# A change to a kernel

A Trainium2 kernel in Tile. Each change is traced through the code before it is run; then its result is given, and at the end why.

## The inputs

From the reference program:

~~~python
D_MODEL = 1024
BATCH = 1
SEQ = 512
DEPTH = 2
MEM_TOKENS = 256
N_BRANCH = 4
BRANCH_DIM = 512
CONV_DIM = 512
CONV_WIDTH = 3
DSA_HEADS = 8
DSA_HEAD_DIM = 64
IDX_HEADS = 8
IDX_DIM = 64
TOPK_MAX = 256
Q_BLOCK = 128
HG_HEADS = 4
HG_DK = 128
HG_DV = 128
HG_CHUNK = 64
MEM_HEADS = 4
MEM_HEAD_DIM = 128
ROPE_THETA = 500000.0
ROT_DIM = DSA_HEAD_DIM // 4
FFN_DIM = ((8 * D_MODEL // 3 + 255) // 256) * 256
EPS = 1e-6
SPLIT_SIZES = (CONV_DIM, CONV_DIM, CONV_DIM,
               DSA_HEADS * DSA_HEAD_DIM, DSA_HEAD_DIM, DSA_HEAD_DIM,
               IDX_HEADS * IDX_DIM, IDX_DIM, IDX_HEADS,
               HG_HEADS * HG_DK, HG_HEADS * HG_DK, HG_HEADS * HG_DV, HG_HEADS * HG_DV,
               MEM_HEADS * MEM_HEAD_DIM,
               N_BRANCH * D_MODEL)
IN_COLS = sum(SPLIT_SIZES)
kernel_name = 'hybrid_gated_conv_dsa_hgrn2_mem'
_drawn_inputs = setup_inputs
def setup_inputs(seed: int = 0) -> dict:
    key = jax.random.key(seed)
    ks = jax.random.split(key, 20)
    f32 = jnp.float32
    def nrm(k, shape, scale):
        return jax.random.normal(k, shape, f32) * scale
    def gain(k, shape):
        return 1.0 + 0.02 * jax.random.normal(k, shape, f32)
    return {
        'x': nrm(ks[0], (BATCH, SEQ, D_MODEL), 1.0),
        'mem': nrm(ks[1], (BATCH, MEM_TOKENS, D_MODEL), 1.0),
        'positions': jnp.broadcast_to(jnp.arange(SEQ, dtype=jnp.int32), (BATCH, SEQ)),
        'norm_mix': gain(ks[2], (DEPTH, D_MODEL)),
        'w_in': nrm(ks[3], (DEPTH, D_MODEL, IN_COLS), D_MODEL ** -0.5),
        'conv_w': nrm(ks[4], (DEPTH, CONV_WIDTH, CONV_DIM), CONV_WIDTH ** -0.5),
        'dsa_q_norm': gain(ks[5], (DEPTH, DSA_HEAD_DIM)),
        'dsa_k_norm': gain(ks[6], (DEPTH, DSA_HEAD_DIM)),
        'hgrn_lower_bounds': nrm(ks[7], (DEPTH, HG_HEADS * HG_DK), 0.5),
        'hgrn_out_norm': gain(ks[8], (DEPTH, HG_DV)),
        'mem_norm': gain(ks[9], (D_MODEL,)),
        'mem_w_kv': nrm(ks[10], (DEPTH, D_MODEL, 2 * MEM_HEADS * MEM_HEAD_DIM), D_MODEL ** -0.5),
        'mem_q_norm': gain(ks[11], (DEPTH, MEM_HEAD_DIM)),
        'mem_k_norm': gain(ks[12], (DEPTH, MEM_HEAD_DIM)),
        'w_lift': nrm(ks[13], (DEPTH, N_BRANCH, BRANCH_DIM, D_MODEL), BRANCH_DIM ** -0.5),
        'w_out': nrm(ks[14], (DEPTH, D_MODEL, D_MODEL), D_MODEL ** -0.5),
        'norm_ffn': gain(ks[15], (DEPTH, D_MODEL)),
        'ffn_w_up': nrm(ks[16], (DEPTH, D_MODEL, 2 * FFN_DIM), D_MODEL ** -0.5),
        'ffn_w_down': nrm(ks[17], (DEPTH, FFN_DIM, D_MODEL), FFN_DIM ** -0.5),
    }
def setup_inputs(seed=0):
    import zlib
    import numpy as np
    out = dict(_drawn_inputs(seed))
    spreads = {}
    factors = {'dsa_q_norm': 8.0,
     'dsa_k_norm': 8.0,
     'hgrn_lower_bounds': 4.192,
     'hgrn_out_norm': 5.98,
     'mem_norm': 8.0,
     'mem_q_norm': 8.0,
     'mem_k_norm': 8.0,
     'norm_ffn': 2.704}
    for name, (base, spread) in spreads.items():
        noise = np.random.default_rng([zlib.crc32(name.encode()), seed]).standard_normal(out[name].shape)
        drawn = base * np.exp(spread * noise) if base else spread * noise
        out[name] = __import__('jax').numpy.asarray(drawn.astype(out[name].dtype))
    for name, factor in factors.items():
        out[name] = (out[name] * factor).astype(out[name].dtype)
    return out
~~~

## The kernel

This version passes the check below. Parts that the changes do not touch are left out, as marked.

~~~python
import math
from contextlib import ExitStack
from itertools import chain, cycle
import numpy as np
import concourse.bass as bass
import concourse.tile as tile
from concourse import mybir
from concourse.masks import make_identity
from concourse._compat import with_exitstack
F32 = mybir.dt.float32
F32R = mybir.dt.float32r
I32 = mybir.dt.int32
# ... lines 13 to 17 left out
P = 128
S = 512
NT = S // P
D = 1024
KD = D // P
DEPTH = 2
MEM = 256
HD = 64
ROT = 16
# ... lines 27 to 37 left out
AHEAD = 3000
# ... lines 39 to 41 left out
AT_BUFS = 2
# ... lines 43 to 46 left out
W_BUFS, RAW_BUFS, G_BUFS, PT_BUFS, PR_BUFS = 4, 3, 4, 2, 5
# ... lines 48 to 60 left out
def hybrid_trunk(ctx: ExitStack, tc: tile.TileContext, x, mem, positions, norm_mix, w_in, conv_w,
# ... lines 62 to 65 left out
    consts = ctx.enter_context(tc.tile_pool(name="consts", bufs=1))
    start = ctx.enter_context(ExitStack())
    state = ctx.enter_context(tc.tile_pool(name="state", bufs=1))
    wpool = ctx.enter_context(tc.tile_pool(name="weights", bufs=2))
    psx = ctx.enter_context(ExitStack())
    bank = {}
    def mixer_banks():
        psx.close()
        pm = psx.enter_context(tc.tile_pool(name="pmm", bufs=MM_BUFS, space=PSUM, reuse_waits="tile"))
        pa = psx.enter_context(tc.tile_pool(name="pat", bufs=2, space=PSUM, reuse_waits="tile"))
        bank.update(mm=lambda: pm.tile([P, 512], F32, name="mm"),
                    at=lambda: pa.tile([P, 512], F32, name="at", bufs=AT_BUFS),
# ... lines 78 to 86 left out
    sp = start.enter_context(tc.tile_pool(name="start", bufs=1))
# ... lines 88 to 92 left out
    def A(dst, src, func, **kw):
        names = tables.get(func, ())
        name = table["set"] if table["set"] in names else next(iter(names), None)
        if name is not None and name != table["set"]:
            load = act.preload_act_table_set(name)
            for u in table["users"]:
                tc.add_manual_dep(load.ins, u.name, order, reason="table set")
            table.update(set=name, load=load.ins, users=[])
        i = act.activation(dst, src, func, **kw)
        if name is not None:
            tc.add_manual_dep(i.ins, table["load"].name, order, reason="table set")
            table["users"].append(i.ins)
        return i
    def mm_ps():
        return bank["mm"]()
    def at_ps():
        return bank["at"]()
# ... lines 110 to 114 left out
    ident = consts.tile([P, P], F32, name="ident")
    make_identity(nc, ident)
    ones_d = consts.tile([P, P], F32, name="ones_d")
    dve.memset(ones_d, 1.0 / D)
# ... lines 119 to 126 left out
    neg = consts.tile([P, 1], F32, name="neg")
    dve.memset(neg, NONC)
    causal_bias = consts.tile([P, P], F32, name="causal_bias")
    dve.memset(causal_bias, 0.0)
    pool.affine_select(causal_bias, causal_bias, pattern=[[-1, P]], compare_op=OP.is_ge, fill=OFF,
                       base=0, channel_multiplier=1)
    future = consts.tile([P, P], U8, name="future")
    dve.tensor_scalar(future, causal_bias, 0.0, None, op0=OP.is_lt)
    tri_f = sp.tile([P, P], F32, name="tri_f")
    dve.memset(tri_f, 1.0)
    pool.affine_select(tri_f, tri_f, pattern=[[1, P]], compare_op=OP.is_ge, fill=0.0, base=0,
                       channel_multiplier=-1)
    tri = consts.tile([P, P], U8, name="tri")
    dve.tensor_copy(tri, tri_f)
    ps = tr_ps()
    for _ in range(WARM):
        pe.matmul(ps[:, :P], ones_d, ones_d, start=True, stop=True)
    rows_m = sp.tile([KD, P], F32, name="rows_m")
    rows = sp.tile([P, P], F32, name="rows")
    n_rows = 70
# ... lines 147 to 155 stand in the diff
                    (32, conv_w.rearrange("l w (c p) -> (l w c) p", p=P)),
                    (56, hgrn_lower_bounds.rearrange("l (c p) -> (l c) p", p=P)),
                    (64, hgrn_out_norm), (66, mem_q_norm), (68, mem_k_norm)):
        (nc.scalar if lo < 56 else nc.gpsimd).dma_start(rows[lo:lo + src.shape[0], :], src)
    prm_m = consts.tile([P, KD], F32, name="prm_m")
    prm = consts.tile([P, n_rows], F32, name="prm")
    first = {}
    def parameters(dst, src, n):
        ps = at_ps()
        pe.transpose(ps[:, :n], src[:n, :], ident[:n, :n])
        return A(dst, ps[:, :n], AF.Copy)
    def behind(i, *names):
        for n in names:
            tc.add_manual_dep(i.ins, first[n].ins.name, order, reason="first work")
    def g_mix(l, c):
        return prm[:, l * KD + c:l * KD + c + 1]
    def g_ffn(l, c):
        return prm[:, 16 + l * KD + c:16 + l * KD + c + 1]
    def g_mem(c):
        return prm_m[:, c:c + 1]
    def g_conv(l, w, c):
        i = 32 + (l * 3 + w) * 4 + c
        return prm[:, i:i + 1]
    def col(i):
        return prm[:, i:i + 1]
    gq_b, gk_b = [], []
    for l in range(DEPTH):
        a = sp.tile([P, HD], F32, name=f"gq_raw{l}")
        nc.gpsimd.dma_start(a, bass.AP(tensor=dsa_q_norm.tensor, offset=dsa_q_norm.offset + l * HD,
# ... lines 185 to 189 left out
        nc.gpsimd.dma_start(b, bass.AP(tensor=dsa_k_norm.tensor, offset=dsa_k_norm.offset + l * HD,
                                       ap=[[0, P], [1, HD]]))
        gk_b.append(b)
    def rstd(dst, ms, y, a):
        A(y, ms, AF.Ln, bias=eps[:, 0:1])
        A(y, y, AF.Exp, scale=-0.5, bias=half[:, 0:1])
        i = A(a, y, AF.Square, scale=2.0)
        dve.scalar_tensor_tensor(a, ms, EPS, a, op0=OP.add, op1=OP.mult)
        dve.scalar_tensor_tensor(dst, a, 3.0, y, op0=OP.subtract, op1=OP.mult, reverse0=True)
        return i
    def rstd_into(dst, ms, scratch, n):
        rstd(dst, ms, scratch(n), scratch(n))
    def small(n, name="small", bufs=12):
        return consts.tile([P, 8], F32, name=name, bufs=bufs)[:, :n]
    def sigmoid(dst, z, e):
        A(e, z, AF.Abs)
        A(e, e, AF.Exp, scale=-1.0)
        A(e, e, AF.Ln, bias=one[:, 0:1])
        dve.scalar_tensor_tensor(e, z, 0.0, e, op0=OP.min, op1=OP.subtract)
        A(dst, e, AF.Exp)
    class Chunk:
        def __init__(self, src, kt, n):
            self.kt, self.step = kt, min(kt, 1024 // n)
            raw = wpool.tile([P, 2048], F32, name="w_raw", bufs=RAW_BUFS)[:, :kt * n].rearrange("p (k n) -> p k n", n=n)
            halves = first.get("n", 0) < 2
            first["n"] = first.get("n", 0) + 1
# ... lines 216 to 221 stand in the diff
            self.parts = []
            for k in range(0, kt, self.step):
                e = min(kt, k + self.step)
                m = (e - k) * n
# ... lines 226 to 232 stand in the diff
        def at(self, k):
            hi, lo = self.parts[k // self.step][1:]
            return hi[:, k % self.step, :], lo[:, k % self.step, :]
        def tile(self, k, j):
            hi, lo = self.at(k)
            return hi[:, j * P:(j + 1) * P], lo[:, j * P:(j + 1) * P]
    def wchunk(src, kt, n):
        return Chunk(src, kt, n)
    def pair(a, k, s=slice(None)):
        return a[0][:, k, s], a[1][:, k, s]
    def features(w, a, js, k0=0, kt=None, pss=None):
        kt = w.kt if kt is None else kt
        pss = [mm_ps() for _ in js] if pss is None else pss
        for ks, _, _ in w.parts:
            for j, ps in zip(js, pss):
                for k in ks:
                    mm3(ps, w.tile(k, j), pair(a, k0 + k), k0 + k == 0, k0 + k == kt - 1)
        return pss
    def tokens(w, a, t, ps, k0=0, kt=None):
        kt = w.kt if kt is None else kt
        for k in range(k0, k0 + w.kt):
            mm3(ps, pair(a, k, slice(t * P, (t + 1) * P)), w.at(k - k0), k == 0, k == kt - 1)
    def mm3(ps, a, b, first, last, go_on=False):
        ah, al = a
# ... lines 257 to 263 stand in the diff
        return (state.tile([P, KD, S], F32R, name="h_hi", bufs=1),
                state.tile([P, KD, S], F32R, name="h_lo", bufs=1))
    def h_chunk(h, ssq, c, gain, xs):
        A(h[0][:, c, :], xs, AF.Copy, scale=gain)
        dve.scalar_tensor_tensor(h[1][:, c, :], xs, gain, f(h[0][:, c, :]), op0=OP.mult, op1=OP.subtract)
        if ssq is not None:
            square(ssq, c, xs)
    def like(a, b):
        return a.rearrange("p (a b) -> p a b", b=P) if len(b.shape) > len(a.shape) else a
    def square(ssq, c, xs):
        if c == 0:
            A(ssq, xs, AF.Square)
        else:
            sq = state.tile([P, S], F32, name="sq", bufs=2)
            A(like(sq, xs), xs, AF.Square)
            dve.tensor_add(ssq, ssq, sq)
    def new_ssq():
        return state.tile([P, S], F32, name="ssq", bufs=1)
    def scratch512(n):
        return state.tile([P, S], F32, name="sq", bufs=2)[:, :n]
    def norm_feature(ssq):
        ps = tr_ps()
        pe.matmul(ps, ones_d, ssq, start=True, stop=True)
# ... lines 287 to 290 left out
        ps = tr_ps()
# ... lines 292 to 296 left out
    def steps(*gens):
        gens = list(gens)
        while gens:
            for g in list(gens):
                if next(g, gens) is gens:
                    gens.remove(g)
# ... lines 303 to 306 left out
    def rope_tables():
# ... lines 308 to 310 left out
        ps = tr_ps()
        pe.transpose(ps[:, :NT], pos_f, ident[:NT, :NT])
# ... lines 313 to 322 left out
        def nearest(dst, src, scale):
            dve.tensor_scalar(dst, src, scale, None, op0=OP.mult)
            dve.tensor_scalar(dst, dst, 1.5 * 2.0 ** 23, None, op0=OP.add)
            dve.tensor_scalar(dst, dst, -1.5 * 2.0 ** 23, None, op0=OP.add)
        n, q, qa, y2, sn, cs, t1 = (tt(f"rope{i}") for i in range(7))
# ... lines 328 to 333 left out
        dve.scalar_tensor_tensor(qa, q, -1.0, q, op0=OP.mult, op1=OP.max)
        dve.tensor_mul(y2, r, r)
        for dst, top in ((sn, 9), (cs, 10)):
            dve.tensor_scalar(dst, y2, -1.0 / (top * (top - 1)), 1.0, op0=OP.mult, op1=OP.add)
            for k in range(top - 2, 1, -2):
                dve.tensor_mul(dst, dst, y2)
                dve.tensor_scalar(dst, dst, -1.0 / (k * (k - 1)), 1.0, op0=OP.mult, op1=OP.add)
        dve.tensor_mul(sn, sn, r)
        dve.tensor_scalar(n, qa, -1.0, 2.0, op0=OP.mult, op1=OP.add)
        dve.tensor_mul(q, q, n)
        dve.tensor_scalar(qa, qa, -1.0, 1.0, op0=OP.mult, op1=OP.add)
        for d, u, v, op in ((sin2, sn, cs, OP.add), (cos2, cs, sn, OP.subtract)):
            dve.tensor_mul(y2, u, qa)
            dve.tensor_mul(t1, v, q)
            dve.tensor_tensor(y2, y2, t1, op=op)
            for hf in range(2):
                dve.tensor_copy(d[:, :, hf * 8:hf * 8 + 8], y2.rearrange("p (a b) -> p a b", b=ROT // 2))
    h = new_h()
    mem_ss = small(2, name="mem_ss", bufs=1)
    mem_r = small(2, name="mem_r", bufs=1)
# ... lines 354 to 383 stand in the diff
        xin = sp.tile([P, NT, D], F32, name="xin")
        for hf in range(2):
            behind(nc.sync.dma_start(xin[:, 2 * hf:2 * hf + 2, :],
                                     x[0, hf * 2 * P:(hf + 1) * 2 * P, :].rearrange("(t p) d -> p t d", p=P)), "load")
            if hf == 0:
                yield
        xs = small(NT, "xs", 1)
# ... lines 391 to 397 stand in the diff
            ps = tr_ps()
            for t in range(NT):
                pe.transpose(ps[:, t * P:(t + 1) * P], xin[:, t, c * P:(c + 1) * P], ident)
            A(xc[:, c, :], ps, AF.Copy)
            h_chunk(h, None, c, g_mix(0, c), xc[:, c, :])
            if c % 2:
                nc.scalar.dma_start(x_dram[:, c - 1:c + 1, :], xc[:, c - 1:c + 1, :])
        yield
        ps = tr_ps()
        for t in range(NT):
            diag = sp.tile([P, P], F32, name="diag", bufs=2)
            dve.tensor_scalar(diag, ident, r_t[:, t:t + 1], float(P), op0=OP.mult, op1=OP.mult)
            pe.matmul(ps[:, t * P:(t + 1) * P], ones_h, diag, start=True, stop=True)
        A(r_b, ps, AF.Copy)
        norms.extend((r_t, r_b))
    def mem_kv(l):
        kv = sp.tile([P, 4, 2, 2, MEM], F32R, name="kv", bufs=1)
        for half in range(2):
            pss = [mm_ps() for _ in range(2)]
            for k0 in (0, 4):
                w = wchunk(mem_w_kv[l][k0 * P:(k0 + 4) * P, half * 512:(half + 1) * 512], 4, 512)
# ... lines 419 to 426 stand in the diff
                for t in range(2):
                    ps = pss[t].rearrange("p (h d) -> p h d", d=P)
                    hi, lo = (kv[:, :, 1, e, t * P:(t + 1) * P] for e in range(2))
                    with tc.high_priority(offset=AHEAD):
                        A(hi, ps, AF.Copy, scale=mem_r[:, t:t + 1])
                        dve.scalar_tensor_tensor(lo, ps, mem_r[:, t:t + 1], f(hi), op0=OP.mult, op1=OP.subtract)
            else:
                kus = [sp.tile([P, 4, P], F32, name="ku", bufs=2) for _ in range(2)]
                ms, r = small(8), small(8, "mk_r", 2)
                for t, ku in enumerate(kus):
                    with tc.high_priority(offset=AHEAD):
                        A(ku.rearrange("p a b -> p (a b)"), pss[t], AF.Copy)
                for t, ku in enumerate(kus):
                    sq = scratch512(S).rearrange("p (a b) -> p a b", b=P)
                    A(sq, ku, AF.Square, scale=P ** -0.5)
                    dve.tensor_reduce(ms[:, 4 * t:4 * t + 4], sq, axis=AX.X, op=OP.add)
                dve.tensor_mul(ms, ms, mem_r2)
                rstd_into(r, ms, small, 8)
                dve.tensor_mul(r, r, mem_r8)
                for t, ku in enumerate(kus):
                    dve.tensor_mul(ku, ku, r[:, 4 * t:4 * t + 4, None].to_broadcast([P, 4, P]))
                for q in range(2):
                    ps = tr_ps()
                    for j in range(2):
                        for t in range(2):
                            pe.transpose(ps[:, (2 * j + t) * P:(2 * j + t + 1) * P], kus[t][:, 2 * q + j, :], ident)
                    ps = ps.rearrange("p (a b) -> p a b", b=MEM)
                    hi, lo = (kv[:, 2 * q:2 * q + 2, 0, e, :] for e in range(2))
                    A(hi, ps, AF.Copy, scale=col(68 + l))
# ... lines 456 to 463 stand in the diff
    nllb = consts.tile([P, H4], F32, name="nllb")
    inv = consts.tile([P, H4], F32, name="inv")
    a0, a1 = prm[:, 56:60], prm[:, 60:64]
    mx, e0, e1, sm, z0 = (small(H4, name=f"lb{i}", bufs=1) for i in range(5))
    dve.tensor_max(mx, a0, a1)
    dve.tensor_sub(e0, a0, mx)
    dve.tensor_sub(e1, a1, mx)
    A(e0, e0, AF.Exp)
    A(e1, e1, AF.Exp)
    dve.tensor_add(sm, e0, e1)
    dve.reciprocal(sm, sm)
    dve.tensor_mul(e0, e0, sm)
    dve.tensor_mul(e1, e1, sm)
    dve.tensor_add(e1, e0, e1)
    dve.tensor_sub(e1, e1, e0)
    dve.tensor_scalar(mx, e1, 2.0 ** -60, None, op0=OP.max)
    A(mx, mx, AF.Ln)
    dve.tensor_scalar(z0, e1, 0.0, OFF, op0=OP.is_le, op1=OP.mult)
    dve.tensor_add(llb, mx, z0)
# ... lines 483 to 486 left out
    def mixer(l, h, norms, cm, cf):
# ... lines 488 to 498 left out
        def after(i, n, m):
            if n == 2 and m == 0:
                for j in (i.ins, table["load"]):
                    tc.add_manual_dep(j, marks["y"].ins.name, order, reason="recurrence's end first")
        def lift(n, y, merged, last=None):
            def gates(m):
                gw = wchunk(w_in[l][:, C_GATE + n * D + m * P:C_GATE + n * D + (m + 2) * P], KD, 256)
                gs = [gate_tile()[:, :S] for _ in range(2)]
                for g, ps in zip(gs, features(gw, h, (0, 1))):
                    with tc.high_priority(offset=AHEAD):
# ... lines 509 to 511 left out
                    else:
                        after(A(g, g, AF.Tanh, scale=0.5), n, m)
# ... lines 514 to 516 left out
            for m in range(0, KD, 2):
                if look:
                    gs, ahead = ahead, gates(m + 2) if m + 2 < KD else None
# ... lines 520 to 523 left out
                for i in range(2):
                    g, pl = gs[i], pls[i]
                    with tc.high_priority(offset=AHEAD):
# ... lines 527 to 533 left out
                    if last is not None:
                        last(m + i)
                yield
# ... lines 537 to 544 left out
        def script(steps, gens):
            for c in steps:
# ... lines 547 to 557 left out
        def conv_branch(y):
            for c2 in range(2):
                us = [gate_tile(), gate_tile()]
                w = wchunk(w_in[l][:, C_AX + c2 * 256:C_AX + (c2 + 1) * 256], KD, 256)
                for u, ps in zip(us, features(w, h, (0, 1))):
                    pool.memset(u[:, 0:2], 0.0)
                    with tc.high_priority(offset=AHEAD):
                        dve.tensor_mul(u[:, 2:], ps, r_b)
                yield
                w = wchunk(w_in[l][:, C_AC + c2 * 256:C_AC + (c2 + 1) * 256], KD, 256)
                for j, ps in enumerate(features(w, h, (0, 1))):
                    c, u = 2 * c2 + j, us[j]
                    v = gate_tile()[:, :S]
                    with tc.high_priority(offset=AHEAD):
                        dve.tensor_mul(v, ps, r_b)
                    dve.tensor_mul(u[:, 2:], u[:, 2:], v)
                    A(v, u[:, 0:S], AF.Copy, scale=g_conv(l, 0, c))
# ... lines 575 to 577 left out
                yield
                w = wchunk(w_in[l][:, C_AB + c2 * 256:C_AB + (c2 + 1) * 256], KD, 256)
                for j, ps in enumerate(features(w, h, (0, 1))):
                    c, u = 2 * c2 + j, us[j][:, 2:]
                    with tc.high_priority(offset=AHEAD):
                        dve.tensor_mul(u, u, ps)
                    A(y[0][:, c, :], u, AF.Copy)
                    dve.tensor_sub(y[1][:, c, :], u, f(y[0][:, c, :]))
                yield
        def mem_branch(mp, y_m):
            r2 = small(NT, "r2", 1)
            dve.tensor_mul(r2, r_t, r_t)
            for q in range(2):
                w = wchunk(w_in[l][:, C_MQ + q * 256:C_MQ + (q + 1) * 256], KD, 256)
                kvs = []
                for j in range(2):
                    k = mp.tile([P, 2, MEM], F32R, name="mk", bufs=2)
# ... lines 595 to 597 left out
                for j, pq in enumerate(features(w, h, (0, 1))):
# ... lines 599 to 601 left out
                    with tc.high_priority(offset=AHEAD):
                        A(qh, pq, AF.Copy, scale=col(66 + l))
                        A(sq, pq, AF.Square)
# ... lines 605 to 614 left out
                yield
                for j in range(2):
                    hh, rs, k = 2 * q + j, rss[j], kvs[j]
                    v = mp.tile([P, 2, MEM], F32R, name="mv", bufs=MV_BUFS)
                    nc.sync.dma_start(f(v), kv_dram[l][:, hh, 1])
                    for hf in range(2):
                        ps = at_ps()
                        for i in range(2):
                            s = slice((2 * hf + i) * P, (2 * hf + i + 1) * P)
                            mm3(ps[:, i * MEM:(i + 1) * MEM], (qgs[j][0][:, s], qgs[j][1][:, s]),
                                (k[:, 0, :], k[:, 1, :]), True, True)
                        mx, sm = small(2), small(2)
                        dve.tensor_reduce(mx, ps.rearrange("p (a b) -> p a b", b=MEM), axis=AX.X, op=OP.max,
                                          negate=True)
                        dve.tensor_mul(mx, mx, rs[:, 2 * hf:2 * hf + 2])
                        prs = []
                        for i in range(2):
                            p = mp.tile([P, MEM], F32, name="mprob", bufs=MP_BUFS)
                            A(p, ps[:, i * MEM:(i + 1) * MEM], AF.Exp, bias=mx[:, i:i + 1],
                              scale=rs[:, 2 * hf + i:2 * hf + i + 1], accum_out=sm[:, i:i + 1])
# ... lines 635 to 637 left out
                        for i, p in enumerate(prs):
                            dve.tensor_scalar(p, p, sm[:, i:i + 1], None, op0=OP.mult)
                            for b in range(2):
                                pe.transpose(pp[:, (2 * b + i) * P:(2 * b + i + 1) * P], p[:, b * P:(b + 1) * P], ident)
                        ph, pl = (mp.tile([P, 2, 2 * P], F32R, name=nm, bufs=1) for nm in ("mpt_hi", "mpt_lo"))
                        pp = pp.rearrange("p (a b) -> p a b", b=2 * P)
                        A(ph, pp, AF.Copy)
                        dve.tensor_sub(pl, pp, f(ph))
                        py = at_ps()[:, :2 * P]
                        for b in range(2):
                            d = slice(b * P, (b + 1) * P)
                            mm3(py, (v[:, 0, d], v[:, 1, d]), (ph[:, b, :], pl[:, b, :]), b == 0, b == 1)
                        d = slice(hf * 2 * P, (hf + 1) * 2 * P)
                        A(y_m[0][:, hh, d], py, AF.Copy)
                        dve.tensor_sub(y_m[1][:, hh, d], py, f(y_m[0][:, hh, d]))
                        yield
        def values(hv):
            ws = [wchunk(w_in[l][k0 * P:(k0 + 4) * P, C_GI:C_GI + 512], 4, 512) for k0 in (0, 4)]
            for t in range(NT):
                ps = mm_ps()
                for k in range(KD):
                    mm3(ps, pair(h, k, slice(t * P, (t + 1) * P)), ws[k // 4].at(k % 4), k == 0, k == KD - 1)
                A(hv[:, t, :], ps, AF.Copy, scale=r_t[:, t:t + 1])
            yield
        with pool_("dsa") as dp:
# ... lines 663 to 667 left out
            def dots(ps, q, k, hh, t, n):
                s = slice(t * P, (t + 1) * P)
                pe.matmul(ps, q[:, hh, s], k[0][:, :n], start=True, stop=False)
                pe.matmul(ps, q[:, hh, s], k[1][:, :n], start=False, stop=True)
            def attend(t, dp2, y_b):
                n = (t + 1) * P
                s = slice(t * P, (t + 1) * P)
                for q in range(2):
                    probs = []
                    for i in range(4):
# ... lines 678 to 681 left out
                        dve.tensor_tensor_reduce(out=p, in0=ps, in1=biases[t], scale=-1.0, scalar=-OFF * 4,
                                                 op0=OP.add, op1=OP.min, accum_out=mx)
                        A(p, p, AF.Exp, bias=mx, scale=-1.0, accum_out=sm)
                        dve.reciprocal(sm, sm)
                        A(p, p, AF.Copy, scale=sm)
                        probs.append(p)
                    pt = dp2.tile([P, NT, S], F32, name="pt", bufs=PT_BUFS)
                    for b in range(t + 1):
                        pp = tr_ps()
                        for e in range(2):
                            for i in range(2):
                                pe.transpose(pp[:, (2 * e + i) * P:(2 * e + i + 1) * P],
                                             probs[2 * i + e][:, b * P:(b + 1) * P], ident)
                        A(pt[:, b, :], pp, AF.Copy)
# ... lines 696 to 701 left out
                    hi, lo = (y_b[x][:, 2 * q:2 * q + 2, s] for x in range(2))
                    A(hi, pv, AF.Copy)
                    dve.tensor_sub(lo, pv, f(hi))
                    yield
            with pool_("idx") as ip:
# ... lines 707 to 710 left out
                def rope(u, heads, t):
# ... lines 712 to 718 left out
                    hf = ROT // 2
                    dve.tensor_sub(v[:, :, 0:hf], a[:, :, 0:hf], b[:, :, hf:])
                    dve.tensor_add(v[:, :, hf:], a[:, :, hf:], b[:, :, 0:hf])
                def headnorm(u, heads, gain):
                    sq = ip.tile([P, 4, HD], F32, name="hn_sq", bufs=1)[:, :heads]
                    A(sq, u, AF.Square, scale=HD ** -0.5)
# ... lines 725 to 730 left out
                def heads_T(dst, h0, u, heads, t):
                    ps = tr_ps()[:, :heads * HD]
                    for i in range(heads // 2):
                        pe.transpose(ps[:, i * P:(i + 1) * P], u[:, i * P:(i + 1) * P], ident)
                    ps = ps.rearrange("p (a b) -> p a b", b=P)
                    s = slice(t * P, (t + 1) * P)
                    for e in range(2):
                        d = dst[:, h0 + e:h0 + heads:2, s]
                        src = ps[e * HD:(e + 1) * HD]
                        A(d[0:HD], src, AF.Copy)
                        dve.tensor_sub(d[HD:P], src, f(d[0:HD]))
                def unit(ps, t, c0, heads):
                    u = ip.tile([P, 4, HD], F32, name="unit", bufs=3)[:, :heads]
                    A(u.rearrange("p a b -> p (a b)"), ps[:, c0:c0 + heads * HD], AF.Copy, scale=r_t[:, t:t + 1])
                    return u
                def twin(ps, t, c0, norm, dst):
                    u = ip.tile([P, 2, HD], F32, name="twin", bufs=2)
                    A(u[:, 0, :], ps[:, c0:c0 + HD], AF.Copy, scale=r_t[:, t:t + 1])
# ... lines 749 to 753 left out
                    pe.transpose(ps, u.rearrange("p a b -> p (a b)"), ident)
                    s = slice(t * P, (t + 1) * P)
                    A(dst[0][:, s], ps, AF.Copy)
# ... lines 757 to 761 left out
                def c_kv(ps, t):
                    A(vt[:, t, :], ps[:, 64:128], AF.Copy, scale=r_t[:, t:t + 1])
# ... lines 764 to 767 left out
                def c_last(ps, t):
                    A(iw[:, t, :], ps[:, 192:200], AF.Copy, scale=r8_t[:, t:t + 1])
# ... lines 770 to 778 left out
                def select(t):
                    n = (t + 1) * P
                    score = ip.tile([P, S], F32, name="score", bufs=1)[:, :n]
                    for hh in range(8):
# ... lines 783 to 785 left out
                        A(rel, ps, AF.Relu, scale=HD ** -0.5)
# ... lines 787 to 792 left out
                    yield
                    for i in range(TOPK // 8):
# ... lines 795 to 797 left out
                        if i % 4 == 3:
                            yield
                    dve.tensor_scalar(biases[t], score, REPL, OFF, op0=OP.not_equal, op1=OP.mult)
                def projections():
                    for c0, n, handle in ((C_DK, 256, c_kv), (C_DK + 256, 256, c_iq), (C_DK + 512, 200, c_last),
                                          (C_DQ, 256, c_q(0)), (C_DQ + 256, 256, c_q(1))):
                        w = wchunk(w_in[l][:, c0:c0 + n], KD, n)
# ... lines 805 to 808 left out
                        yield
                y_m, y_a = new_y(mix2), new_y(mix)
                mix.tile([P, SPACER_R], F32, name="spacer_r")
                with pool_("memat", "left") as mp:
                    sel = chain(select(1), select(2), select(3))
                    script(EARLY[l], {"b": projections(), "c": conv_branch(y_a), "m": mem_branch(mp, y_m), "s": sel})
                mgp = cf.enter_context(pool_("mgp", "left"))
                merged = mgp.tile([P, KD, S], F32, name="merged")
# ... lines 817 to 820 left out
            with pool_("att", "left") as dp2:
                weave(chain(lift(0, y_a, merged), values(hv)), chain(*(attend(t, dp2, y_b) for t in range(NT))), R2)
        with pool_("hgrn") as hp:
# ... lines 824 to 840 left out
            def logits():
                for q in range(2):
                    for nm, base in (("zf", C_GF), ("zq", C_GQ), ("zg", C_GG)):
                        w = wchunk(w_in[l][:, base + q * 256:base + (q + 1) * 256], KD, 256)
                        for j, ps in enumerate(features(w, h, (0, 1))):
                            z = zs[nm, 2 * q + j] = tmp(nm, 2)
                            with tc.high_priority(offset=AHEAD):
                                dve.tensor_mul(z, ps, r_b)
                        yield
            def head(hh):
# ... lines 851 to 853 left out
                A(e, e, AF.Exp, scale=-1.0)
                c = slice(hh, hh + 1)
                if l == 0:
                    A(e, e, AF.Ln, bias=one[:, 0:1])
                else:
                    A(e, e, AF.Ln, scale=inv[:, c], bias=inv[:, c])
                dve.scalar_tensor_tensor(ls, z, 0.0, e, op0=OP.min, op1=OP.subtract)
                dve.tensor_sub(z, ls, z)
                if l:
                    A(e, ls, AF.Abs, bias=nllb[:, c])
                    A(e, e, AF.Exp, scale=-1.0)
# ... lines 865 to 898 left out
                yield
                pa = at_ps()
                for t in range(NT):
                    s = slice(t * P, (t + 1) * P)
# ... lines 903 to 909 left out
                for t in range(NT - 1):
                    pe.transpose(pk[:, t * P:(t + 1) * P], ks[:, t * P:(t + 1) * P], ident)
                kst = hp.tile([P, NT - 1, P], F32, name="kst")
                A(kst, pk[:, :(NT - 1) * P].rearrange("p (a b) -> p a b", b=P), AF.Copy)
# ... lines 914 to 918 left out
                for t in range(NT - 1):
                    u = pu[:, t * P:(t + 1) * P]
                    if t == 0:
                        A(st[:, 0, :], u, AF.Copy)
# ... lines 923 to 926 left out
                for t in range(NT):
                    s = slice(t * P, (t + 1) * P)
# ... lines 929 to 935 left out
                A(osq, po, AF.Square)
                pm = tr_ps()
                if hh < 3:
                    oh, ol = (hp.tile([P, S], F32R, name=nm) for nm in ("osq_hi", "osq_lo"))
                    A(oh, osq, AF.Copy)
# ... lines 941 to 949 left out
                A(y_c[0][:, hh, :], y, AF.Copy)
                dve.tensor_sub(y_c[1][:, hh, :], y, f(y_c[0][:, hh, :]))
                yield
            script(HG[l], {"z": logits(), "H": chain(*(head(hh) for hh in range(4))), "l": lift(1, y_b, merged)})
# ... lines 954 to 957 left out
        sx = (res.tile([P, KD // 2, 768], F32R, name="s_hi"), res.tile([P, KD // 2, 768], F32R, name="s_lo"))
        if last_layer:
            xr = res.tile([P, NT, D], F32, name="x_tok")
        else:
            xr = res.tile([P, KD, S], F32, name="xT")
            for c in range(KD):
                nc.sync.dma_start(xr[:, c, :], x_dram[:, c, :])
        with pool_("outp") as op:
            mg = (op.tile([P, KD, S], F32R, name="mg_hi"), op.tile([P, KD, S], F32R, name="mg_lo"))
            xcs = {}
            def x_at(m):
                if not last_layer:
                    return xr[:, m, :]
                if m not in xcs:
                    xcs[m] = op.tile([P, S], F32, name="xc", bufs=3) if m < KD - 1 else xr[:, :, m * P:(m + 1) * P]
                    nc.sync.dma_start(xcs[m], like(x_dram[:, m, :], xcs[m]))
                return xcs[m]
            def last(m):
                A(mg[0][:, m, :], merged[:, m, :], AF.Copy, scale=0.5)
                dve.scalar_tensor_tensor(mg[1][:, m, :], merged[:, m, :], 0.5, f(mg[0][:, m, :]),
                                         op0=OP.mult, op1=OP.subtract)
            run(lift(2, y_c, merged, last))
            h2 = new_h()
            ssq2 = new_ssq()
            def turned(m):
                ps = tr_ps()
                ps3 = ps.rearrange("p (a b) -> p a b", b=P)
                for t in range(NT):
                    pe.transpose(ps[:, t * P:(t + 1) * P], like(x_at(m), ps3)[:, t], ident)
                A(xr[:, :, m * P:(m + 1) * P], ps3, AF.Copy)
            def forms(m):
                square(ssq2, m, x_at(m))
                if last_layer and m < KD - 1:
                    turned(m)
# ... lines 992 to 996 left out
                a, b = slice(0, S // 2), slice(S // 2, S)
                A(u, x_at(c), AF.Copy, scale=g_ffn(l, c))
                A(like(v, x_at(m)), x_at(m), AF.Copy, scale=g_ffn(l, m))
# ... lines 1000 to 1003 left out
                for dst, n, src in ((h2, slice(c, c + 1), u), (h2, slice(m, m + 1), v)):
                    A(dst[0][:, n, :], src[:, None, :], AF.Copy)
                    dve.tensor_sub(dst[1][:, n, :], src[:, None, :], f(dst[0][:, n, :]))
                for s, src in ((slice(0, S), w), (slice(S, S + S // 2), z)):
                    A(sx[0][:, k, s], src, AF.Copy)
                    dve.tensor_sub(sx[1][:, k, s], src, f(sx[0][:, k, s]))
            residual(x_at, w_out[l], mg, KD, 256, None, None, None, done=forms)
        return h2, sx, ssq2, xr, merged, (lambda: turned(KD - 1)) if last_layer else (lambda: None)
    def residual(x_at, w2d, a, kt, cols, h2, ssq2, gain, spill=False, done=None):
        for m0 in range(0, KD, cols // P):
            ws = []
            k0 = 0
            per = 2048 // cols
            while k0 < kt:
                n = min(per, kt - k0)
                ws.append((k0, n, wchunk(w2d[k0 * P:(k0 + n) * P, m0 * P:m0 * P + cols], n, cols)))
                k0 += n
            pss = [mm_ps() for _ in range(cols // P)]
            for js in ([range(cols // P)] if m0 + cols // P < KD else [[j] for j in range(cols // P)]):
                for k0, n, w in ws:
                    features(w, a, js, k0, kt, [pss[j] for j in js])
            for j in range(cols // P):
                m = m0 + j
                xm = x_at(m)
                dve.tensor_add(xm, xm, like(pss[j], xm))
# ... lines 1029 to 1034 left out
    def down_tokens(x_tok, w2d, a, kt, store):
        for c0 in range(0, D, 512):
            cols = slice(c0, c0 + 512)
            pss = [mm_ps() for _ in range(NT)]
            for k0 in range(0, kt, 4):
                n = min(4, kt - k0)
                w = wchunk(w2d[k0 * P:(k0 + n) * P, cols], n, 512)
                for ks, _, _ in w.parts:
                    for t in range(NT):
                        for k in ks:
                            mm3(pss[t], pair(a, k0 + k, slice(t * P, (t + 1) * P)), w.at(k),
                                k0 + k == 0, k0 + k == kt - 1)
            for t in range(NT):
                dve.tensor_add(x_tok[:, t, cols], x_tok[:, t, cols], pss[t])
                if store:
                    nc.sync.dma_start(out[0][t * P:(t + 1) * P, cols], x_tok[:, t, cols])
    class Block:
        def __init__(self, raw, n):
            self.raw, self.n = raw, n
            self.parts = []
        def rows(self, src, odd, i):
            return src.rearrange("(k e p) n -> p k e n", e=2, p=P)[:, 2 * i:2 * i + 2, odd, :]
        def load(self, src, odd):
            self.moves = [nc.sync.dma_start(self.raw[:, 2 * i:2 * i + 2, :], self.rows(src, odd, i)) for i in range(2)]
            return self
        def add(self, src, odd, behind=(), how=None):
            for i in range(2):
                m = nc.gpsimd.dma_start(self.raw[:, 2 * i:2 * i + 2, :], self.rows(src, odd, i), accum_op=OP.add)
                for b in behind:
# ... lines 1064 to 1066 left out
        def plus(self, other):
            for i in range(2):
                with tc.high_priority(offset=AHEAD):
                    k = slice(2 * i, 2 * i + 2)
                    dve.tensor_add(self.raw[:, k, :], self.raw[:, k, :], other.raw[:, k, :])
        def split(self, act_behind=(), dve_behind=()):
            parts = []
            for i in range(2):
                hi, lo = (wpool.tile([P, 1024], F32R, name=nm, bufs=W_BUFS)[:, :2 * self.n].rearrange("p (k n) -> p k n", n=self.n)
                          for nm in ("w_hi", "w_lo"))
                with tc.high_priority(offset=AHEAD):
                    for i, others in ((A(hi, self.raw[:, 2 * i:2 * i + 2, :], AF.Copy), act_behind),
                                      (dve.tensor_sub(lo, self.raw[:, 2 * i:2 * i + 2, :], f(hi)), dve_behind)):
                        for o in others:
                            tc.add_manual_dep(i.ins, o.ins.name, order, reason="product that comes first")
                parts.append((hi, lo))
            return parts
    def ffn(l, h, sx, ssq, xr, spare, late):
        last = l == DEPTH - 1
# ... lines 1086 to 1092 left out
        with tc.tile_pool(name="ffn", bufs=1) as fp:
# ... lines 1094 to 1105 left out
            def product(pss, form, parts, first, mid=None):
                src, odd, s0 = form
                n = parts[0][0].shape[2]
                for i, (hi, lo) in enumerate(parts):
                    for t in range(2):
                        for k in range(2):
                            kk = 2 * i + k
                            c = kk if odd is None else 2 * kk + odd
                            mm3(pss[t][:, :n], pair(src, c, slice(s0 + t * P, s0 + (t + 1) * P)),
                                (hi[:, k, :], lo[:, k, :]), first and kk == 0, kk == 3, not first)
                    if i == 0 and mid is not None:
                        mid()
            def turn(tiles, t0, q):
                n = widths[q]
                base = 4 * (q % 3)
                for t, src in enumerate(tiles):
                    ps = tr_ps()
                    for i in range(n // P):
                        pe.transpose(ps[:, i * P:(i + 1) * P], src[:, i * P:(i + 1) * P], ident)
                    ps = ps[:, :n].rearrange("p (a b) -> p a b", b=P)
                    hi, lo = (x[:, base:base + n // P, (t0 + t) * P:(t0 + t + 1) * P] for x in a)
                    A(hi, ps, AF.Copy)
                    dve.tensor_sub(lo, ps, f(hi))
# ... lines 1129 to 1143 left out
            def p5(q):
                d = st[q]
                d["C"] = accs("C")
                product(d["C"], S1, d["X"].split(*zip(*st[q - 1]["g"]) if q else ()), True)
            def p1(q, mid=None):
# ... lines 1149 to 1151 left out
                product(d["A"], A11, w.split(), True, mid)
            def p6(q):
# ... lines 1154 to 1157 left out
                product(d["B"], S2, d["X"].split(), True)
            def p3(q):
                d = st[q]
                product(d["C"], S4, d["Y"].split(), False)
                d["Y"].add(up_w(q), 0)
            def p2(q):
                d = st[q]
                w = block(widths[q], "w_raw" if q else "f_raw").load(gate_w(q), 1)
                product(d["A"], A12, w.split(), False)
                d["X"].plus(w)
            def p7(q):
                product(st[q]["B"], S3, st[q]["Y"].split(), False)
            def p4(q):
# ... lines 1171 to 1173 left out
                product(d["BC"[q == Q - 1]], A22, d["X"].split(), q == Q - 1)
            def silu_mul(dst, src, t, other):
                return (A(dst, src, AF.Silu, scale=norm["r"][:, t:t + 1]),
                        dve.scalar_tensor_tensor(dst, other, norm["n"][:, t:t + 1], dst, op0=OP.mult, op1=OP.mult))
            pending = []
            def flush():
                for args in pending:
                    turn(*args)
                pending.clear()
            def hi_prio():
                return tc.high_priority(offset=AHEAD)
            def down(q):
# ... lines 1186 to 1190 left out
                if last:
# ... lines 1192 to 1203 left out
            for q in range(Q):
# ... lines 1205 to 1215 left out
                with hi_prio():
                    for t in range(2):
                        A(d1[t], d["A"][t][:, :n], AF.Copy)
# ... lines 1219 to 1229 left out
                turn(g, 0, q)
# ... lines 1231 to 1243 left out
    for l in range(DEPTH):
        with ExitStack() as ctx_ffn:
            with ExitStack() as ctx_mix:
                hf, sx, ssq, xr, spare, late = mixer(l, h, (lambda: (norm_token(ssq), norm_feature(ssq))) if l else (lambda: norms),
                                        ctx_mix, ctx_ffn)
            ffn_banks()
            h, ssq = ffn(l, hf, sx, ssq, xr, spare, late)
# ... lines 1251 to 1256 left out
def kernel(**inputs):
# ... lines 1258 to 1260 left out
    from concourse import mybir as _mybir
    from concourse.bass_utils import run_bass_kernel_spmd as _run
# ... lines 1263 to 1276 left out
~~~

## The check

Each version is built for the chip and then run in the instruction-level simulator with its race detector on. The run must end, and the outputs must be finite and agree with the reference within bounds. A version can fail by a data race, a semaphore race, a deadlock, NaN or inf, wrong values, a read of memory that it has not written, or a refusal by the build. The simulator fills memory that was never written with NaN and refuses most reads of bytes that still belong to an earlier tile. Tile gives a tile its slot at its first write; tiles of one tag take their slots in the order in which the code first writes them, while other ready work may be reordered; a deadlock over slots is found when the kernel is built.

## Change 1, to the kernel above

~~~diff
--- before.py
+++ after.py
@@ -147,9 +147,10 @@
     warm = consts.tile([P, 1], F32, name="warm")
     A(warm, one, AF.Exp)
     mem_in = sp.tile([P, 2, D], F32, name="mem_in")
-    for hf in range(2):
+    def load_mem(hf):
         cs = slice(hf * D // 2, (hf + 1) * D // 2)
         nc.sync.dma_start(mem_in[:, :, cs], mem[0][:, cs].rearrange("(t p) d -> p t d", p=P))
+    load_mem(0)
     nc.scalar.dma_start(rows_m, mem_norm.rearrange("(c p) -> c p", p=P))
     for lo, src in ((0, norm_mix.rearrange("l (c p) -> (l c) p", p=P)),
                     (16, norm_ffn.rearrange("l (c p) -> (l c) p", p=P)),
@@ -216,6 +217,8 @@
             for k in ((0, kt // 2) if halves else (0,)):
                 e = k + kt // 2 if halves else kt
                 first["load"] = nc.sync.dma_start(raw[:, k:e], src[k * P:e * P].rearrange("(k p) n -> p k n", p=P))
+                if first["n"] == 1 and k == 0:
+                    load_mem(1)
                 first.setdefault("landing", []).append(first["load"])
                 if first["n"] == 3:
                     tc.add_manual_dep(first["load"].ins, first["landing"][1].ins.name, landed, reason="more urgent transfer")
@@ -226,7 +229,7 @@
                 hi, lo = (wpool.tile([P, 1024], F32R, name=nm, bufs=W_BUFS)[:, :m].rearrange("p (k n) -> p k n", n=n)
                           for nm in ("w_hi", "w_lo"))
                 with tc.high_priority(offset=AHEAD):
-                    behind(A(hi, raw[:, k:e], AF.Copy), "mt" if "w" in first else "mt3" if k else "prm")
+                    behind(A(hi, raw[:, k:e], AF.Copy), f"mt{min(7, 4 * first['n'] - 3 + k)}")
                     dve.tensor_sub(lo, raw[:, k:e], f(hi))
                 self.parts.append((range(k, e), hi, lo))
             first["w"] = True
@@ -257,7 +260,7 @@
         bh, bl = b
         pe.matmul(ps, ah, bh, start=first, stop=False, skip_group_check=go_on)
         pe.matmul(ps, ah, bl, start=False, stop=False, skip_group_check=go_on)
-        pe.matmul(ps, al, bh, start=False, stop=last, skip_group_check=go_on)
+        return pe.matmul(ps, al, bh, start=False, stop=last, skip_group_check=go_on)
     x_dram = nc.dram_tensor("x_spill", [P, KD, S], F32, kind="Internal").ap()
     kv_dram = [nc.dram_tensor(f"kv{l}", [P, 4, 2, 2, MEM], F32, kind="Internal").ap() for l in range(DEPTH)]
     def new_h():
@@ -354,30 +357,37 @@
     mem_sq = sp.tile([P, D], F32, name="mem_sq")
     mt = (sp.tile([P, KD, MEM], F32R, name="mt_hi"), sp.tile([P, KD, MEM], F32R, name="mt_lo"))
     mem_r2, mem_r8 = small(8, name="mem_r2", bufs=1), small(8, name="mem_r8", bufs=1)
-    def mem_in_T():
-        def turned(c):
+    def mem_in_T(cs):
+        for c in cs:
             ps = tr_ps()
             for t in range(2):
-                first["turn"] = pe.transpose(ps[:, t * P:(t + 1) * P], mem_in[:, t, c * P:(c + 1) * P], ident)
-            return ps
-        first["prm"] = parameters(prm_m, rows_m, KD)
-        for c in range(KD):
-            ps = turned(c)
-            first["mt" if c > 3 else "mt3"] = A(mt[0][:, c, :], ps[:, :MEM], AF.Copy, scale=g_mem(c))
+                turn = pe.transpose(ps[:, t * P:(t + 1) * P], mem_in[:, t, c * P:(c + 1) * P], ident)
+                if c == 4:
+                    behind(turn, "product")
+            if c < 2:
+                first["turn"] = turn
+            first[f"mt{c}"] = A(mt[0][:, c, :], ps[:, :MEM], AF.Copy, scale=g_mem(c))
             dve.scalar_tensor_tensor(mt[1][:, c, :], ps[:, :MEM], g_mem(c), f(mt[0][:, c, :]),
                                      op0=OP.mult, op1=OP.subtract)
+    def mem_begin():
+        first["prm"] = parameters(prm_m, rows_m, KD)
+        mem_in_T(range(KD // 2))
         ps = at_ps()
         for _ in range(FILL):
             behind(pe.matmul(ps[:, :P], ones_d, ones_d, start=True, stop=True), "turn")
+    def mem_rest():
+        with tc.high_priority(offset=AHEAD):
+            mem_in_T(range(KD // 2, KD))
         for t in range(2):
-            behind(A(mem_sq, mem_in[:, t, :], AF.Square, scale=D ** -0.5, accum_out=mem_ss[:, t:t + 1]), "mt")
+            behind(A(mem_sq, mem_in[:, t, :], AF.Square, scale=D ** -0.5, accum_out=mem_ss[:, t:t + 1]), "mt7")
         rstd_into(mem_r, mem_ss, small, 2)
         dve.tensor_copy(mem_r8.rearrange("p (a b) -> p a b", b=4), mem_r[:, :, None].to_broadcast([P, 2, 4]))
         dve.tensor_mul(mem_r2, mem_r8, mem_r8)
+        yield from ()
     norms = []
     def first_h():
+        yield
         parameters(prm, rows, n_rows)
-        yield
         rope_tables()
         yield
         yield
@@ -391,7 +401,7 @@
         r_t = small(NT, "rstd_t", 2)
         r_b = state.tile([P, S], F32, name="rstd", bufs=1)
         for t in range(NT):
-            behind(A(mem_sq, xin[:, t, :], AF.Square, scale=D ** -0.5, accum_out=xs[:, t:t + 1]), "mt")
+            behind(A(mem_sq, xin[:, t, :], AF.Square, scale=D ** -0.5, accum_out=xs[:, t:t + 1]), "mt7")
         rstd_into(r_t, xs, small, NT)
         xc = sp.tile([P, KD, S], F32, name="xc")
         for c in range(KD):
@@ -419,8 +429,9 @@
                 for ks, _, _ in w.parts:
                     for t in range(2):
                         for k in ks:
-                            mm3(pss[t], pair(mt, k0 + k, slice(t * P, (t + 1) * P)), w.at(k),
-                                k0 + k == 0, k0 + k == KD - 1)
+                            first.setdefault("product", mm3(
+                                pss[t], pair(mt, k0 + k, slice(t * P, (t + 1) * P)), w.at(k),
+                                k0 + k == 0, k0 + k == KD - 1))
                 if k0 == 0:
                     yield
             if half:
@@ -456,8 +467,8 @@
                     dve.scalar_tensor_tensor(lo, ps, col(68 + l), f(hi), op0=OP.mult, op1=OP.subtract)
             nc.scalar.dma_start(kv_dram[l][:, :, half], f(kv[:, :, half]))
             yield
-    mem_in_T()
-    steps(chain(mem_kv(0), mem_kv(1)), first_h())
+    mem_begin()
+    steps(chain(mem_kv(0), mem_kv(1)), chain(mem_rest(), first_h()))
     start.close()
     H4 = 4
     llb = consts.tile([P, H4], F32, name="llb")
~~~

### Trace

1. Hunks in order.
 - Hunk 1: the `mem_in` load becomes `load_mem(hf)`. Only half 0 (columns 0..511) is issued at once.
 - Hunk 2: `load_mem(1)` is issued inside `Chunk.__init__` when `first["n"] == 1 and k == 0`.
 - Hunk 3: the order edge on the weight's hi copy now names `mt{min(7, 4n-3+k)}`.
 - Hunk 4: `mm3` returns its last matmul.
 - Hunk 5: `mem_in_T` takes a range. `mem_begin` does chunks 0..3 and the FILL matmuls; `mem_rest` does chunks 4..7, the squares and `mem_r`, `mem_r8`, `mem_r2`. In `first_h`, the first `yield` moves ahead of `parameters(prm, rows, n_rows)`.
 - Hunk 6: the xin squares are placed behind "mt7".
 - Hunk 7: `first.setdefault("product", mm3(...))`.
 - Hunk 8: `mem_begin()`, then `steps(chain(mem_kv(0), mem_kv(1)), chain(mem_rest(), first_h()))`.

2. Hunks 1 and 2: is each half of `mem_in` written before it is read? Half 0 covers columns 0..511, which are c = 0..3 at 128 columns each. `mem_begin` runs `mem_in_T(range(4))`, whose last read is column 511. `first["n"]` goes from 0 to 1 in the first chunk before the load loop. `halves` is true there (0 < 2), so k takes 0 and 2, and `load_mem(1)` is issued once, at k = 0. That first chunk is built by `mem_kv(0)` in its first step. The readers of columns 512..1023 are `mem_in_T(range(4, 8))` and the squares in `mem_rest`, traced in the other generator's first step, which comes later. The writes are traced ahead of the reads, so the dependencies exist.

3. Hunk 3: does each key exist when it is looked up? Here kt = 4 and n = 512, so step = min(4, 2) = 2 and k is 0 or 2. Chunk 1 asks for mt1 and mt3, both set in `mem_begin`. Chunk 2 (n = 2) asks for mt5 and mt7. Chunk 3 gives 9, clipped to mt7, and every later chunk also gets mt7. Chunk 2 is built after the first `yield` of `mem_kv(0)`. In between, the second generator has run `mem_rest`, which sets mt4..mt7. No KeyError arises.

4. Hunk 7: `setdefault` evaluates its argument on every trip, so no matmul is dropped, and the first result stays. "product" is set in `mem_kv`'s first step, at k0 = 0, before `behind(turn, "product")` looks it up at c = 4. The parameter `first` inside `mm3` is a local bool and does not touch the dict.

5. Could the c = 4 edge close a cycle? The transposes of c = 4 wait for the third matmul of the first product. That product needs `mt[0]` and `mt[1]` at k = 0, written from the c = 0 bank. It also needs part 0 of chunk 1, whose hi copy is behind mt1, and a bank from `mm_ps`. None of these needs c >= 4. Chunk 1's second part is behind mt3, also earlier. The c = 4 tile follows c = 0..3 in the order of the transpose banks, and those are read by ACT and VectorE work that depends on nothing later. The bodies of `tr_ps` are left out, but the printed edges form no loop. FILL waits on "turn", the c = 1 transpose, which precedes it.

6. Hunk 5's generators: how does the chained one advance? `mem_rest` ends in `yield from ()`, which makes it a generator that yields nothing. The first `next` on `chain(mem_rest(), first_h())` runs the whole of `mem_rest`, exhausts it, enters `first_h` and stops at the new leading `yield`. `parameters(prm, rows, n_rows)` has not yet been traced. In the old code, the first step of `first_h` traced it before stopping.

7. Who reads `prm` next? `steps` walks its list in order, so round 2 resumes `mem_kv(0)` first. It leaves `if k0 == 0: yield` and runs k0 = 4: `wchunk`, then the products, with no yield since k0 is not 0. The `for k0` loop ends. half = 0, so the `else` branch runs: `kus`, squares, `rstd_into(r, ms, small, 8)`, the multiply by `mem_r8`, then for q = 0 four transposes and
 `A(hi, ps, AF.Copy, scale=col(68 + l))`
 followed by a `dve.scalar_tensor_tensor` with `col(68 + l)`. With l = 0, `col(68)` is `prm[:, 68:69]`. No yield stands between the k0 = 0 one and this read; the next comes after `nc.scalar.dma_start(kv_dram...)`.

8. Has anything else written `prm` by then? `prm = consts.tile([P, n_rows], ...)` only names the tile. The one printed writer is `parameters(prm, rows, n_rows)`, whose `A(dst, ps[:, :n], AF.Copy)` writes it. `mem_begin` writes `prm_m`, a different tile, from `rows_m`. So the program order is:
 - round 1: `mem_kv` k0 = 0; then `mem_rest` and the bare yield.
 - round 2: `mem_kv` k0 = 4 with the read of `prm` column 68 (q = 0 and q = 1); then `parameters(prm)` and `rope_tables`.
 Could the scheduler put the write first anyway? Dependencies come from the access history in traced order. A read ahead of the write yields a write-after-read edge, which holds the write behind the read. The DMAs into `rows` do not help, since it is `prm` that is unwritten. Every schedule has the read first.

9. The remaining operands of that branch: `mem_r2` and `mem_r8` are read at half 0 in round 2, and both were written in `mem_rest` in round 1. `mem_r` is read only at half 1. `g_mix` is read in `first_h` after `parameters(prm)`. The xin squares name mt7, which exists. The lower-bounds code reads `prm[:, 56:60]` after `steps` has finished. Only `col(68)` is moved ahead of its writer.

10. Weighing: loads, keys, edges and the returned matmul all hold. The leading `yield` in `first_h` delays the only write of `prm` past the first read of its column 68, in layer 0's memory key normalisation. This is certain on every schedule. The fault is a read of a tile never written, as the scale of an ACT copy and then as a VectorE scalar. It would be met before any NaN reaches an output. A builder refusal over a tile read before its first write is conceivable, but it would be the same fault in another place. The forecast is a read of unwritten memory.

Verdict before the run: it reads memory that it has not written, or goes out of bounds (chance of passing: 4 in 100).

### Result

The version read memory that it had not written, or went out of bounds.

~~~text
RuntimeError: Attempt to read data for sbuf tensor prm_129 (id: 22) accessed memory that's uninitialized
~~~

## Trying a fix

Steps 7 and 8 found it: `prm_129` is the `prm` tile, first read as `col(68 + l)` in `mem_kv(0)`'s second step. Its only printed write must be traced in the first round, so the leading `yield` of `first_h` moves back behind `parameters`.

~~~diff
--- before.py
+++ after.py
@@ -387,6 +387,6 @@
     norms = []
     def first_h():
+        parameters(prm, rows, n_rows)
         yield
-        parameters(prm, rows, n_rows)
         rope_tables()
         yield
~~~

The first `next` on the chain now runs `mem_rest` and then `parameters(prm, rows, n_rows)`, before `mem_kv(0)` resumes, so the read of column 68 depends on the write. The count of yields and the order of the `at_ps` tiles are those of the passing kernel. What remains is a second fault behind the first: the "product" and `mt` edges or left-out bank code. The printed edges form no loop, so passing is likely. Chance of passing: 91 in 100.

The patched version passed the check.

The run confirms that tracing `parameters` before the `yield` closes the fault; the patched version was not run on a chip. This is a cure: the read of column 68 now depends on its write. It gives up only the moved `yield` of hunk 5, so that copy is again traced in round 1, after `mem_rest`. Another place, which was not run, is a `yield` in `mem_kv` before the half 0 normalisation. No run tested each of the other hunks alone.

## Why change 1 failed

The rule comes from the code and the message: the part of a tile that a read such as the scale of an ACT copy or a VectorE scalar takes must be written earlier in traced order. A write traced later can at best be ordered behind that read, whatever the scheduler does.

In the kernel before the change, `parameters(prm, rows, n_rows)` stood before the first `yield` of `first_h`, which protected the read.

On a chip (not run) the scale for layer 0's memory keys would be whatever bytes SBUF held, so the results would be harmed too.

The trace in hindsight. The forecast was right. Steps 6 to 8 decided it.

Step 9 has one false phrase: "`mem_r` is read only at half 1". `mem_rest` itself also reads it, in `dve.tensor_copy(mem_r8..., mem_r[...])`, after `rstd_into` has written it, so the step's conclusion stands.

The recounts hold: the keys are mt1 and mt3, then mt5 and mt7, then 9 clipped to mt7, and column 68 lies within `n_rows = 70`.

Step 5 rested partly on the left-out body of `tr_ps`. The failing run reached execution, and the patched version passed with the same "product" edge, which settles the deadlock doubt. The passing run showed no second fault.

To carry over. When a `yield` is moved in generators that a round-robin such as `steps` interleaves, list round by round which writes and reads are traced, and check that whatever a read takes is still written earlier in traced order.
